# A change to a kernel

A Trainium2 kernel in Tile for eight cores. Each change is traced through the code before it is run; then its result is given, and at the end why.

## The inputs

From the reference program:

~~~python
D_MODEL = 1024
BATCH = 1
SEQ = 512
DEPTH = 2
D_MIX = D_MODEL
W_GROUP = D_MIX // 4
HEAD_DIM = 64
ROT_DIM = HEAD_DIM // 4
ROPE_THETA = 500000.0
Q_BLOCK = 128
EPS = 1e-6
DSA_HEADS = W_GROUP // HEAD_DIM
IDX_HEADS = 8
IDX_DIM = 32
IDX_ROT = IDX_DIM // 4
DSA_TOPK = 256
NSA_HEADS = W_GROUP // HEAD_DIM
CMP_LEN = 32
CMP_STRIDE = 16
SLC_BLOCK = 64
SLC_TOPN = 16
WINDOW = 512
CONV_WIDTH = 3
POOL_GROUPS = 4
POOL_WINDOWS = (2, 4, 8, 16)
POOL_CH = W_GROUP // POOL_GROUPS
D_IN = sum(w for _, w in IN_SPLITS)
kernel_name = "hybrid_parallel_dsa_nsa_conv_pool"
take_rows = jax.vmap(lambda a, i: a[i])
_drawn_inputs = setup_float32
def setup_float32(seed: int = 0) -> dict:
    key = jax.random.key(0)
    ks = jax.random.split(key, 11)
    f32 = jnp.float32
    x = jax.random.normal(ks[0], (BATCH, SEQ, D_MODEL), f32)
    norm_w = 1.0 + 0.1 * jax.random.normal(ks[1], (DEPTH, D_MODEL), f32)
    w_in = jax.random.normal(ks[2], (DEPTH, D_MODEL, D_IN), f32) * D_MODEL ** -0.5
    w_out = jax.random.normal(ks[3], (DEPTH, D_MIX, D_MODEL), f32) * D_MIX ** -0.5
    conv_w = jax.random.normal(ks[4], (DEPTH, CONV_WIDTH, W_GROUP), f32) * CONV_WIDTH ** -0.5
    pe_cmp = 0.02 * jax.random.normal(ks[5], (DEPTH, CMP_LEN, HEAD_DIM), f32)
    w_cmp_k = jax.random.normal(ks[6], (DEPTH, CMP_LEN * HEAD_DIM, HEAD_DIM), f32) * (CMP_LEN * HEAD_DIM) ** -0.5
    w_cmp_v = jax.random.normal(ks[7], (DEPTH, CMP_LEN * HEAD_DIM, HEAD_DIM), f32) * (CMP_LEN * HEAD_DIM) ** -0.5
    pool_w = jax.random.normal(ks[8], (DEPTH, POOL_GROUPS, POOL_CH, POOL_CH), f32) * POOL_CH ** -0.5
    pool_scale = 1.0 + 0.1 * jax.random.normal(ks[9], (DEPTH, W_GROUP), f32)
    final_norm_w = 1.0 + 0.1 * jax.random.normal(ks[10], (D_MODEL,), f32)
    return {"x": x, "norm_w": norm_w, "w_in": w_in, "w_out": w_out, "conv_w": conv_w,
            "pe_cmp": pe_cmp, "w_cmp_k": w_cmp_k, "w_cmp_v": w_cmp_v, "pool_w": pool_w,
            "pool_scale": pool_scale, "final_norm_w": final_norm_w}
def setup_float32(seed=0):
    import zlib
    import numpy as np
    out = dict(_drawn_inputs(seed))
    spreads = {}
    factors = {'pe_cmp': 8.0}
    for name, (base, spread) in spreads.items():
        noise = np.random.default_rng([zlib.crc32(name.encode()), seed]).standard_normal(out[name].shape)
        drawn = base * np.exp(spread * noise) if base else spread * noise
        out[name] = __import__('jax').numpy.asarray(drawn.astype(out[name].dtype))
    for name, factor in factors.items():
        out[name] = (out[name] * factor).astype(out[name].dtype)
    return out
def setup_inputs():
    return {k: jnp.asarray(v).astype(jnp.bfloat16) for k, v in setup_float32(0).items()}
~~~

## The kernel

This version passes the check below. Parts that the changes do not touch are left out, as marked.

~~~python
import ml_dtypes
import numpy as np
import concourse.bass as bass
from concourse import mybir
BF = mybir.dt.bfloat16
F32 = mybir.dt.float32
ALU = mybir.AluOpType
ACT = mybir.ActivationFunctionType
AX = mybir.AxisListType
GROUPS = [list(range(8))]
NEG = -1e30
EPS = 1e-6
L, D, T = 2, 1024, 512
CMP_N = 31
WINS = (2, 4, 8, 16)
NOSYNC = mybir.DependencyInfo(mybir.DependencyClass.NoSync, mybir.DependencyReason.DATA)
SYNC = mybir.DependencyInfo(mybir.DependencyClass.Sync, mybir.DependencyReason.DATA)
def input_shard_spec():
    return {}
BCOL, FCOL = {}, {}
def _layout(cols, widths):
    off = 0
# ... lines 23 to 27 left out
NB = NB0 + _layout({}, [])
# ... lines 29 to 33 left out
NB = _off
NF = _layout(FCOL, [("cs", 48), ("ccos", 32), ("csin", 32), ("winv", 4), ("swap", 128), ("corr", 128), ("pair", 128)])
def _tables():
    q, j = np.meshgrid(np.arange(4), np.arange(16), indexing="ij")
    f32 = np.zeros((8, 128, NF), np.float32)
    b16 = np.zeros((8, 128, NB), np.float32)
# ... lines 40 to 47 left out
    def put(tab, cols, c, name, off, val, rows=slice(None)):
        a = cols[name][0] + off
        tab[c, rows, a : a + val.shape[-1]] = val
    for c in range(8):
# ... lines 52 to 62 left out
        for ch in range(2):
# ... lines 64 to 80 left out
        for tl in range(2):
# ... lines 82 to 84 left out
            put(b16, BCOL, c, "cmpm", 32 * tl, np.tile(np.where(ok, 0, NEG), (4, 1)))
# ... lines 86 to 92 left out
    return f32, b16.astype(ml_dtypes.bfloat16)
def bc(ap, axis, n):
    v = ap.unsqueeze(axis)
    shape = list(v.shape)
    shape[axis] = n
    return v.to_broadcast(shape)
class Planner:
    def __init__(self):
        self.events, self.now, self.held, self.freed = {}, 0.0, set(), {}
    def mark(self, name):
        self.events[name] = self.now
    def unlock(self, name):
        self.held.remove(name)
        self.freed[name] = self.now
    def run(self, streams):
        free = {}
        live = [[0.0, rank, g, next(g, None)] for rank, g in enumerate(streams)]
        while True:
            best = None
            for st in live:
                want = st[3]
                if want is None:
                    continue
                if want[0] == "on":
                    if want[1] not in self.events:
                        continue
                    start = max(st[0], self.events[want[1]])
                elif want[0] == "at":
                    start = max(st[0], want[1])
                elif want[0] == "lock":
                    if want[1] in self.held:
                        continue
                    start = max(st[0], self.freed.get(want[1], 0.0))
                else:
                    start = max(st[0], free.get(want[0], 0.0))
                if best is None or (start, st[1]) < best[0]:
                    best = ((start, st[1]), st)
            if best is None:
                assert all(st[3] is None for st in live), [st[3] for st in live]
                return
            (start, _), st = best
            want = st[3]
            if want[0] in ("on", "at", "lock"):
                st[0] = start
                if want[0] == "lock":
                    self.held.add(want[1])
            else:
                free[want[0]] = start + want[1]
                st[0] = start + want[1] + 0.15
            self.now = st[0]
            st[3] = next(st[2], None)
def kernel(tc, ins, outs):
    nc = tc.nc
    out = outs[0]
    pid = nc.partition_id()
    tf, tb16 = _tables()
    f32_dram = nc.inline_tensor(tf)
# ... lines 150 to 154 left out
    ):
        def S(shape, dt, name, tag=None, bufs=1):
            return sb.tile(shape, dt, name=name, tag=tag or name.split("_")[0], bufs=bufs)
        def P(shape, dt, name, tag, bufs):
            return ps.tile(shape, dt, name=name, tag=tag, bufs=bufs)
        V, A, G, M = nc.vector, nc.scalar, nc.gpsimd, nc.tensor
        dma = nc.sync.dma_start
# ... lines 162 to 166 left out
        def after(d, *on):
            for o in on:
                tc.add_manual_dep(d.ins, o.ins.name, SYNC, reason="paced load")
        def behind(i, *on):
            for o in on:
                tc.add_manual_dep(i.ins, o.ins.name, NOSYNC, reason="issue order")
            return i
        xr = S([64, D], BF, "xr")
        xv = ins["x"].rearrange("b (q c j) d -> q (b c) j d", q=4, c=8)
        b16 = S([128, NB], BF, "b16")
        vrow = S([16, 128], BF, "vrow")
        wv = [ins["w_in"][l].rearrange("(k p) n -> p k n", p=128) for l in range(L)]
        wi_, wo, pw = [], [], []
        wc = S([128, 32, 128], BF, "wc")
        G.memset(wc[:], 0.0)
        for l in range(L):
            wi_.append(S([128, 8, 3380], BF, f"win{l}"))
            wo.append(S([128, 8, 1024], BF, f"wo{l}"))
            pw.append(S([128, 2, 128], BF, f"pw{l}"))
        vrow2 = S([16, 128], BF, "vrow2")
        perow = S([64, 128], BF, "perow")
        pev = ins["pe_cmp"].rearrange("l p d -> (l p) d")
        dma(out=b16[:, 0:NB0], in_=b16a_dram[:, :])
        dma(out=vrow[:], in_=ins["norm_w"].rearrange("l (k p) -> (l k) p", p=128))
        dma(out=wi_[0][:, 0:4, 256:680], in_=wv[0][:, 0:4, 256:680])
        for q in range(4):
            (nc.sync, nc.scalar)[q % 2].dma_start(out=xr[16 * q : 16 * q + 16, :], in_=xv[q, bass.ds(pid, 1)].rearrange("o j d -> (o j) d"))
        A.dma_start(out=vrow2[0:12, :], in_=ins["conv_w"].rearrange("l j (c p) -> (l j c) p", p=128))
        A.dma_start(out=vrow2[12:16, :], in_=ins["pool_scale"].rearrange("l (c p) -> (l c) p", p=128))
        A.dma_start(out=perow[:, 0:64], in_=pev)
        A.dma_start(out=perow[:, 64:128], in_=pev)
        for l in range(L):
            G.memset(pw[l][:], 0.0)
            for hf in range(2):
                A.dma_start(out=pw[l][64 * hf : 64 * hf + 64, :, 64 * hf : 64 * hf + 64],
                            in_=ins["pool_w"][l, hf::2].rearrange("g c d -> c g d"))
        bulk = []
        def load(dst, src, *on):
            d = dma(out=dst, in_=src)
            if len(bulk) >= 3:
                after(d, bulk[-3])
                behind(d, bulk[-1])
            after(d, *on)
            bulk.append(d)
        def load_w(l, a, b, *on):
            st = 4 if b - a > 300 else 8
            for k in range(0, 8, st):
                load(wi_[l][:, k : k + st, a:b], wv[l][:, k : k + st, a:b], *on)
        load(wi_[0][:, 4:8, 256:680], wv[0][:, 4:8, 256:680])
        dma(out=b16[:, NB0:NB], in_=b16b_dram[bass.ds(pid, 1)].rearrange("o p f -> (o p) f"))
        f32 = S([128, NF], F32, "f32")
        dma(out=f32[:], in_=f32_dram[bass.ds(pid, 1)].rearrange("o p f -> (o p) f"))
        load_w(0, 1192, 1588)
        load_w(0, 0, 256)
        load_w(0, 936, 1192)
        load_w(0, 680, 936)
        def B(name, off=0, n=None):
            a, b = BCOL[name]
            return b16[:, a + off : (b if n is None else a + off + n)]
        def F(name, off=0, n=None):
            a, b = FCOL[name]
            return f32[:, a + off : (b if n is None else a + off + n)]
        ident, ones = B("ident"), B("ones")
        E = {(0, 0): B("E", 0, 128), (1, 0): B("E", 128, 128), (1, 1): B("E", 256, 128)}
        cml = B("cml")
        vps = P([128, 16], BF, "vps", "tp", 1)
        M.transpose(vps[:], vrow[:], ident[0:16, 0:16])
        nwT = S([128, 16], F32, "nwT")
        V.tensor_copy(nwT[:], vps[:])
        xps = P([128, 8, 64], BF, "xps", "xo", 1)
        for k in range(8):
            M.transpose(xps[:, k, :], xr[:, 128 * k : 128 * k + 128], ident[0:64, 0:64])
        xsrc = xps[:]
        vec = S([128, 16], F32, "vec")
        peT = S([128, 64], BF, "peT")
        cdg, pwf, pwu = {}, {}, {}
        def early_tables():
            vps2 = P([128, 16], BF, "vps2", "big", 1)
            M.transpose(vps2[:], vrow2[:], ident[0:16, 0:16])
            V.tensor_copy(vec[:], vps2[:])
            for l in range(L):
                cdg[l] = S([128, 6, 128], BF, f"cdg{l}")
                pwf[l] = S([128, 2, 128], BF, f"pwf{l}")
                pwu[l] = S([128, 2, 128], BF, f"pwu{l}")
                for i in range(6):
                    V.tensor_scalar(out=cdg[l][:, i, :], in0=ident, scalar1=vec[:, 6 * l + i : 6 * l + i + 1], scalar2=None, op0=ALU.mult)
        def pool_tables():
            pps = P([128, 64], BF, "pps", "big", 1)
            M.transpose(pps[:], perow[:], ident[0:64, 0:64])
            V.tensor_copy(peT[:], pps[:])
            for l in range(L):
                for ch in range(2):
                    V.tensor_scalar(out=pwf[l][:, ch, :], in0=pw[l][:, ch, :], scalar1=F("winv", 2 * ch, 1), scalar2=None, op0=ALU.mult)
                    V.tensor_scalar(out=pwu[l][:, ch, :], in0=pw[l][:, ch, :], scalar1=F("winv", 2 * ch + 1, 1), scalar2=None, op0=ALU.mult)
        def rope(dst, src, c2, s2, H, half, rows, name, parts=None, eng=None):
            eng = eng or V
            m1 = S([rows, H, 2 * half], F32, f"m1{name}")
            m2 = S([rows, H, 2, half], F32, f"m2{name}")
            eng.tensor_tensor(out=m1[:], in0=src, in1=bc(c2, 1, H), op=ALU.mult)
            for i in range(2):
                eng.tensor_tensor(out=m2[:, :, i, :], in0=src[:, :, half * (1 - i) : half * (1 - i) + half],
                                in1=bc(s2[:, half * i : half * i + half], 1, H), op=ALU.mult)
            m2v = m2[:].rearrange("p h a d -> p h (a d)")
            for d, lo, hi in parts or ((dst, 0, H),):
                i = eng.tensor_tensor(out=d, in0=m1[:, lo:hi], in1=m2v[:, lo:hi], op=ALU.add)
            return i
        def gather(dst, src, pat, tag, **kw):
            with tc.collective(replica_groups=GROUPS, shared_outs=[dst], sems=1, stream=tag) as cc:
                cc.remote_dma_broadcast_einops(dst, src, remote_sem=cc.sems[0], repeat=pat, **kw)
                cc.wait_inc(cc.sems[0], 16, acquire=[dst])
# ... lines 277 to 282 left out
        for l in range(L):
# ... lines 284 to 292 left out
            if l == 0:
                early_tables()
            def proj(t, off, lo, hi, start, stop):
                for k in range(8):
                    M.matmul(t[:, off : off + hi - lo], lhsT=xw[:, k, :], rhs=w[:, k, lo:hi],
                             start=start and k == 0, stop=stop and k == 7)
            ms = P([64, 1], F32, n_("ms"), "tp", 1)
            for k in range(8):
                M.matmul(ms[:], lhsT=sq[:, k, :], rhs=ones[:, 0:1], start=k == 0, stop=k == 7)
            p0 = P([64, 512], F32, n_("p0"), "mm", 2)
            proj(p0, 0, 320, 680, True, True)
            lnr = S([64, 1], F32, n_("lnr"))
            r = S([64, 1], F32, n_("r"))
            A.activation(out=lnr[:], in_=ms[:], func=ACT.Ln, bias=epsc[0:64])
            A.activation(out=r[:], in_=lnr[:], func=ACT.Exp, scale=-0.5)
            r8 = S([64, 2], F32, n_("r8"))
            A.activation(out=r8[:, 0:1], in_=r[:], func=ACT.Copy, scale=0.125)
            A.activation(out=r8[:, 1:2], in_=r[:], func=ACT.Copy, scale=-1.0)
            rb = S([128, 64], F32, n_("rb"))
            hT = S([128, 8, 64], BF, n_("hT"))
            csr = S([64, 48], F32, n_("csr"))
            V.tensor_scalar(out=csr[:], in0=F("cs")[0:64], scalar1=r[:], scalar2=None, op0=ALU.mult)
            csq = S([64, 32], F32, n_("csq"))
            G.tensor_scalar(out=csq[:], in0=csr[:, 0:32], scalar1=0.125, scalar2=None, op0=ALU.mult)
            def rcopy(dst, src, s=None):
                A.activation(out=dst, in_=src, func=ACT.Copy, scale=r[:] if s is None else s)
            p1 = P([64, 512], F32, n_("p1"), "mm", 2)
            def proj1(ks):
                for k in ks:
                    for off, lo, hi in ((0, 1192, 1576), (384, 256, 320), (448, 1576, 1588)):
                        M.matmul(p1[:, off : off + hi - lo], lhsT=xw[:, k, :], rhs=w[:, k, lo:hi],
                                 start=k == 0 and off == 0, stop=k == 7 and off == 448)
            itok = S([64, 9, 32], BF, n_("itok"))
            idx9 = p0[:, 64:352].rearrange("p (h d) -> p h d", d=32)
# ... lines 327 to 337 left out
            X = S([64, 8, 16], BF, n_("X"))
            V.scalar_tensor_tensor(out=X[:], in0=bc(p0[:, 352:360], 2, 16), scalar=r[:], in1=bc(B("eq16")[0:64], 1, 8),
                                   op0=ALU.mult, op1=ALU.mult)
            qips = P([32, 8, 64], BF, n_("qips"), "big", 1)
            for h in range(8):
                M.transpose(qips[:, h, :], itok[:, h, :], ident[0:64, 0:64])
            qiT = S([32, 4, 8, 16], BF, n_("qiT"))
            V.tensor_copy(qiT[:], qips[:].rearrange("p h (q r) -> p q h r", q=4))
            msb = P([128, 64], F32, n_("msb"), "big", 1)
            for k in range(8):
                M.matmul(msb[:], lhsT=ones, rhs=sq[:, k, :], start=k == 0, stop=k == 7)
            proj1(range(3, 8))
            A.activation(out=rb[:], in_=msb[:], func=ACT.Ln, bias=epsc[:])
            A.activation(out=rb[:], in_=rb[:], func=ACT.Exp, scale=-0.5)
            wps = P([128, 4], F32, n_("wps"), "tp", 1)
            M.matmul(wps[:], lhsT=X[:].rearrange("p h r -> p (h r)"), rhs=B("ind")[0:64], start=True, stop=True)
            wcol = S([128, 4], F32, n_("wcol"))
            V.tensor_copy(wcol[:], wps[:])
            wsel = S([128, 4, 32], BF, n_("wsel"))
            for q in (3, 2, 1):
                G.tensor_scalar(out=wsel[:, q, :], in0=B("et", 32 * (q % 2), 32), scalar1=wcol[:, q : q + 1], scalar2=None, op0=ALU.mult)
            if l == 0:
                pool_tables()
            scw = P([128, 256], F32, n_("scw"), "oT", 1)
            scp = scw[:]
            for ln in range(0, 128, 32):
                M.matmul(scp[ln : ln + 32, :], lhsT=ident[:, ln : ln + 32], rhs=cml, start=True, stop=ln == 64,
                         tile_position=(0, ln))
            ktok = S([64, 384], BF, n_("ktok"))
            G.memset(ktok[:, 192:256], 0.0)
            k3 = p1[:, 128:512].rearrange("p (h d) -> p h d", d=128)
            kt3 = ktok[:, 0:192].rearrange("p (h d) -> p h d", d=64)
            rcopy(kt3[:, :, 16:64], k3[:, :, 16:64])
            rope(kt3[:, :, 0:16], k3[:, :, 0:16], csr[:, 0:16], csr[:, 16:32], 3, 8, 64, n_("k"))
            rcopy(ktok[:, 256:384], p1[:, 0:128])
            rcopy(vtok[:, 64:192].rearrange("p (s d) -> p s d", d=64), k3[:, 0:2, 64:128])
            gcl = S([64, 12], F32, n_("gcl"))
            V.tensor_scalar(out=gcl[:], in0=p1[:, 448:460], scalar1=r8[:, 1:2], scalar2=80.0, op0=ALU.mult, op1=ALU.min)
            p2 = P([64, 512], F32, n_("p2"), "mm", 2)
            kps = P([128, 3, 64], BF, n_("kps"), "big", 1)
            for s in range(3):
                M.transpose(kps[:, s, :], ktok[:, 128 * s : 128 * s + 128], ident[0:64, 0:64])
            kmine = S([128, 192], BF, n_("kmine"))
            V.tensor_copy(kmine[:], kps[:].rearrange("p s t -> p (s t)"))
            kall = S([128, 8, 192], BF, n_("kall"))
            vall = S([128, 4, 192], BF, n_("vall"))
            gather(kall[:], kmine[:], "R p f -> S p R f", "k")
            gather(vall[:], vtok[:], "R (q j) f -> S (R j) q f", "v", sizes={"q": 4})
            proj(p2, 256, 936, 1192, True, True)
            q8 = p2[:].rearrange("p (h d) -> p h d", d=64)
            qa = S([64, 4, 64], BF, n_("qa"))
            qb = S([64, 4, 2, 64], BF, n_("qb"))
            rcopy(qb[:, :, 0, 16:64], q8[:, 4:8, 16:64], r8[:, 0:1])
            rope(qb[:, :, 0, 0:16], q8[:, 4:8, 0:16], csq[:, 0:16], csq[:, 16:32], 4, 8, 64, n_("q"))
            G.tensor_copy(qb[:, :, 1, :], qb[:, :, 0, :])
            V.tensor_tensor(out=hT[:], in0=xw[:], in1=bc(rb[:], 1, 8), op=ALU.mult)
            def keysT(lo, hi, s, nq):
                return kall[lo:hi, :, 64 * s : 64 * s + 64].rearrange("p r (q j) -> p q r j", j=16)[:, 0:nq]
            kiq = kiall[:].rearrange("p r (q j) -> p q r j", j=16)
            lgs = {}
            for q in (3, 2, 1):
                nk = 128 * (q + 1)
                lgs[q] = P([128, 512], F32, n_(f"lg{q}"), "mm" if q == 1 else "S", 2)
                M.matmul(lgs[q][:, 0:nk], lhsT=qiT[:, q].rearrange("p h r -> p (h r)"), rhs=kiq[:, 0 : q + 1], start=True, stop=True)
            for q in (3, 2, 1):
                nk = 128 * (q + 1)
                rl = S([128, 512], BF, n_(f"rl{q}"), "rl", 2)
                if q != 2:
                    A.activation(out=rl[:, 0:nk], in_=lgs[q][:, 0:nk], func=ACT.Relu)
                else:
                    V.tensor_scalar(out=rl[:, 0:nk], in0=lgs[q][:, 0:nk], scalar1=0.0, scalar2=None, op0=ALU.max)
                for half in range(2 if q > 1 else 1):
                    ln = 64 * half + 32 * (q // 2)
                    n = min(nk - 256 * half, 256)
                    M.matmul(scp[ln : ln + 32, 0:n], lhsT=wsel[:, q, :], rhs=rl[:, 256 * half : 256 * half + n],
                             start=False, stop=q == 1 or q == 2, tile_position=(0, ln))
            sc = S([128, 256], F32, n_("sc"))
            A.copy(sc[:], scp)
            load_w(l, 1588, 1844, kie)
            for a in (1844, 2868, 2356):
                load_w(l, a, a + 512)
            load(wc[0:64, :, 0:64], ins["w_cmp_k"][l].rearrange("(p d) e -> d p e", d=64))
            load(wc[64:128, :, 64:128], ins["w_cmp_v"][l].rearrange("(p d) e -> d p e", d=64))
            for a in (4, 6, 2, 0):
                load(wo[l][:, a : a + 2], ins["w_out"][l, 128 * a : 128 * a + 256].rearrange("(k p) n -> p k n", p=128))
            if l == 0:
                load_w(1, 256, 680)
                load_w(1, 1192, 1588)
                load_w(1, 0, 256)
                load_w(1, 936, 1192)
                load_w(1, 680, 936)
            if last:
                fnw2 = S([128, 512], BF, "fnw2")
                for h in range(2):
                    dma(out=fnw2[64 * h : 64 * h + 64, :],
                        in_=ins["final_norm_w"][512 * h : 512 * h + 512].unsqueeze(0).to_broadcast([64, 512]))
            plan = Planner()
            mark, unlock = plan.mark, plan.unlock
            at = dict(cd=7.0, wc=10.0, wo=16.0)
            selb = S([128, 256], BF, n_("selb"))
            def th_sel():
                srt = S([128, 128], F32, n_("srt"))
                wk = [S([128, 256], F32, n_("wk0")), S([128, 256], F32, n_("wk1"))]
                cur = scw
                for i in range(16):
                    yield "D", 0.335
                    V.max(out=srt[:, 8 * i : 8 * i + 8], in_=cur[:])
                    if i < 15:
                        yield "D", 0.335
                        V.match_replace(out=wk[i % 2][:], in_to_replace=srt[:, 8 * i : 8 * i + 8], in_values=cur[:], imm_value=-3e38)
                        cur = wk[i % 2]
                    if i == 0:
                        mark("scw")
                yield "lock", "big"
                yield "PE", 0.45
                swp = P([128, 128], F32, n_("swp"), "big", 1)
                M.matmul(swp[:], lhsT=F("swap"), rhs=srt[:], start=True, stop=True)
                mg = S([128, 128], F32, n_("mg"))
                thr = S([128, 1], F32, n_("thr"))
                yield "D", 0.2
                V.tensor_tensor(out=mg[:], in0=srt[:], in1=swp[:, ::-1], op=ALU.max)
                unlock("big")
                yield "D", 0.2
                V.tensor_reduce(out=thr[:], in_=mg[:], axis=AX.X, op=ALU.min)
                yield "D", 0.26
                V.tensor_scalar(out=selb[:], in0=sc[:], scalar1=thr[:], scalar2=NEG, op0=ALU.is_lt, op1=ALU.mult)
                mark("selb")
            qaT = S([64, 2, 4, 32], BF, n_("qaT"))
            qbT = S([128, 2, 4, 32], BF, n_("qbT"))
            gcol = S([128, 2, 3], F32, n_("gcol"))
            def th_q():
                yield "lock", "tp"
                yield "PE", 0.2
                qps = P([128, 4, 64], BF, n_("qpsb"), "tp", 1)
                for h in range(4):
                    M.transpose(qps[:, h, :], qb[:, h].rearrange("p a d -> p (a d)"), ident[0:64, 0:64])
                yield "A", 0.26
                A.copy(qbT[:], qps[:].rearrange("p h (t r) -> p t h r", t=2))
                mark("qb")
                unlock("tp")
                gsg = S([64, 12], BF, n_("gsg"))
                ge = S([64, 12], F32, n_("ge"))
                yield "A", 0.3
                sigmoid_tail(gsg[:], ge[:], gcl[:])
                yield "lock", "tp"
                yield "PE", 0.1
                gps = P([128, 2, 3], F32, n_("gps"), "tp", 1)
                for t in range(2):
                    for h in range(4):
                        M.matmul(gps[32 * h : 32 * h + 32, t, :], lhsT=ident[0:64, 32 * t : 32 * t + 32],
                                 rhs=gsg[:, 3 * h : 3 * h + 3], start=True, stop=True)
                yield "A", 0.06
                A.copy(gcol[:], gps[:])
                unlock("tp")
                yield "PE", 1.0
                proj(p2, 0, 0, 256, True, True)
                yield "A", 0.3
                rcopy(qa[:, :, 16:64], q8[:, 0:4, 16:64], r8[:, 0:1])
                yield "D", 0.6
                rope(qa[:, :, 0:16], q8[:, 0:4, 0:16], csq[:, 0:16], csq[:, 16:32], 4, 8, 64, n_("qx"))
                yield "lock", "tp"
                yield "PE", 0.2
                qps = P([128, 4, 64], BF, n_("qpsa"), "tp", 1)
                for h in range(4):
                    M.transpose(qps[0:64, h, :], qa[:, h, :], ident[0:64, 0:64])
                yield "A", 0.26
                A.copy(qaT[:], qps[0:64].rearrange("p h (t r) -> p t h r", t=2))
                mark("qa")
                unlock("tp")
            kcT = S([64, 32], BF, n_("kcT"))
            vct = S([32, 64], BF, n_("vct"))
            def th_cmp():
                yield "at", at["wc"]
                yield "lock", "tp"
# ... lines 512 to 547 left out
            def projT(dst, i, c0, n):
                for k in range(8):
                    M.matmul(dst[:, i, :], lhsT=w[:, k, c0 : c0 + 128], rhs=hT[:, k, :], start=i == 0 and k == 0, stop=i == n - 1 and k == 7)
# ... lines 551 to 553 left out
            def th_gates():
                for part, cols in ((0, [1588, 1716, 680, 808]), (1, [2612, 2740, 3124, 3252])):
                    if part:
                        yield "at", at["cd"]
                    yield "lock", "big"
                    pg = P([128, 4, 64], F32, n_(f"pg{part}"), "big", 1)
                    for i, c0 in enumerate(cols):
                        yield "PE", 0.35
                        projT(pg, i, c0, 4)
                    s4 = slice(4 * part, 4 * part + 4)
                    yield "A", 0.26
                    A.copy(gx[:, s4], pg[:])
                    yield "A", 0.3
                    A.activation(out=gt[:, s4], in_=pg[:], func=ACT.Relu, bias=c80[:])
                    unlock("big")
                    yield "A", 0.3
                    A.activation(out=gt[:, s4], in_=gt[:, s4], func=ACT.Exp, scale=-1.0, bias=c80[:])
                    yield "A", 0.3
                    A.activation(out=gt[:, s4], in_=gt[:, s4], func=ACT.Ln, bias=1.0)
                    yield "A", 0.3
                    A.activation(out=gt[:, s4], in_=gt[:, s4], func=ACT.Exp, scale=-1.0)
                    yield "P", 0.6
                    G.tensor_tensor(out=sg[:, s4], in0=gt[:, s4], in1=gx[:, s4], op=ALU.mult)
                    mark("sg%d" % part)
            mixC = S([128, 2, 64], BF, n_("mixC"))
            mixD = S([128, 2, 64], BF, n_("mixD"))
            def th_cd():
                yield "at", at["cd"]
                yield "lock", "big"
                pc = P([128, 8, 64], F32, n_("pc"), "big", 1)
                for i, c0 in enumerate([2100, 2228, 2356, 2484, 2868, 2996, 1844, 1972]):
                    yield "PE", 0.35
                    projT(pc, i, c0, 8)
                ccx = S([128, 8, 64], F32, n_("ccx"), "xres")
                yield "A", 0.48
                A.copy(ccx[:], pc[:])
                unlock("big")
                umine = S([128, 4, 4, 16], BF, n_("umine"))
                uv = umine[:].rearrange("p q s j -> p s q j")
# ... lines 593 to 632 left out
                for ch in range(2):
                    yield "D", 0.13
                    V.scalar_tensor_tensor(out=mixD[:, ch, :], in0=t2[:, ch, :], scalar=vec[:, 12 + 2 * l + ch : 13 + 2 * l + ch],
                                           in1=sg[:, 6 + ch, :], op0=ALU.mult, op1=ALU.mult)
                mark("cd")
                unlock("tp")
            def causal(t, mr):
                return [(256 * h, 256, E[(t, h)], mr) for h in range(t + 1)]
            def branch(nm, t, lhsT, rhs, nk, masks, gate, v, acc, floor=False, late=None):
                sp = P([128, 512], F32, n_(f"sp{nm}"), "S", 2)
                yield "PE", 0.3 + 1.1 * nk / 512
                M.matmul(sp[:, 0:nk], lhsT=lhsT, rhs=rhs, start=True, stop=False)
                for i, (off, wid, ml, mr) in enumerate(masks):
                    M.matmul(sp[:, off : off + wid], lhsT=ml, rhs=mr, start=False, stop=late is None and i == len(masks) - 1)
                if late:
                    yield "on", "selb"
                    yield "PE", 0.3
                    for i, (off, wid, ml, mr) in enumerate(late):
                        M.matmul(sp[:, off : off + wid], lhsT=ml, rhs=mr, start=False, stop=i == len(late) - 1)
                nb = S([128, 1], F32, n_(f"nb{nm}"))
                yield "D", 0.07 + 0.53 * nk / 512
                V.tensor_reduce(out=nb[:], in_=sp[:, 0:nk], axis=AX.X, op=ALU.max, negate=True)
                if floor:
                    yield "P", 0.17
                    G.tensor_scalar(out=nb[:], in0=nb[:], scalar1=-NEG / 10, scalar2=None, op0=ALU.min)
                pr = S([128, nk], BF, n_(f"pr{nm}"), "pr", 2)
                sm = S([128, 1], F32, n_(f"sm{nm}"))
                yield "A", 0.25 + 0.41 * nk / 512
                A.activation(out=pr[:], in_=sp[:, 0:nk], func=ACT.Exp, bias=nb[:], accum_out=sm[:])
                rc = S([128, 1], F32, n_(f"rc{nm}"))
                yield "D", 0.07
                if floor:
                    V.tensor_scalar(out=sm[:], in0=sm[:], scalar1=1e-30, scalar2=None, op0=ALU.max)
                V.reciprocal(rc[:], sm[:])
                dg = S([128, 128], BF, n_(f"dg{nm}"), "dg", 3)
                if late:
                    yield "D", 0.16
                    V.tensor_scalar(out=dg[:], in0=ident, scalar1=rc[:], scalar2=None, op0=ALU.mult)
                else:
                    yield "P", 0.42
                    G.tensor_scalar(out=dg[:], in0=ident, scalar1=rc[:], scalar2=gate, op0=ALU.mult, op1=ALU.mult)
                nch = max(nk // 128, 1)
                kw = min(nk, 128)
                pt = P([128, 4, 128], F32, n_(f"pt{nm}"), "mm", 2)
                yield "PE", 0.1 * nch
                for c in range(nch):
                    M.matmul(pt[0:kw, c, :], lhsT=pr[:, kw * c : kw * c + kw], rhs=dg[:], start=True, stop=True)
                pb = S([128, 4, 128], BF, n_(f"pb{nm}"), "pb", 2)
                if late and nch == 4:
                    yield "A", 0.26
                    A.copy(pb[:, 0:2, :], pt[:, 0:2, :])
                    V.tensor_copy(pb[:, 2:4, :], pt[:, 2:4, :])
                else:
                    yield "A", 0.05 + 0.42 * nch / 4
                    A.copy(pb[0:kw, 0:nch, :], pt[0:kw, 0:nch, :])
                if late:
                    yield "on", "mixB"
                    if accA[0] is None:
                        accA[0] = P([128, 2, 64], F32, n_("oA"), "oT", 1)
                yield "PE", 0.1 * nch
                for c in range(nch):
                    pv = pb[0:kw, c, :].rearrange("k (a b r) -> k a b r", a=2, b=2)
                    acc[1] += 1
                    for par in range(2):
                        M.matmul(acc[0][64 * par : 64 * par + 64, :, 32 * t : 32 * t + 32], lhsT=v(c), rhs=pv[:, :, par, :],
                                 start=acc[1] == 1, stop=acc[1] == acc[2])
                if acc[1] == acc[2]:
                    mark(acc[3])
# ... lines 701 to 710 left out
            dsa = lambda t: branch(f"a{t}", t, qaT[:, t], keysT(0, 64, 1, 2 * t + 2), 256 * (t + 1), causal(t, cml), None,
                                   lambda c: vall[:, c, 0:64], accA, late=causal(t, selb[:]))
            def th_lane(first, t):
                yield "on", "scw"
                yield "on", "qb"
                if accB[0] is None:
                    accB[0] = P([128, 2, 64], F32, n_("oB"), "oT", 1)
                yield from first(0)
                yield from first(1)
                yield "on", "kc"
                yield from cmp(t)
                yield "on", "qa"
                yield from dsa(t)
            def th_mixB():
                yield "on", "oB"
                yield "on", "sg0"
                yield "D", 0.2
                V.tensor_tensor(out=mixB[:], in0=accB[0][:], in1=sg[:, 0:2], op=ALU.mult)
                mark("mixB")
# ... lines 730 to 733 left out
            def oproj(c, mix, fin):
                if last:
                    for h in range(2):
                        M.matmul(xob[0][64 * h : 64 * h + 64, :], lhsT=mix, rhs=wo[l][:, c, 512 * h : 512 * h + 512],
                                 start=False, stop=fin, tile_position=(0, 64 * h))
                else:
                    for d in range(8):
                        M.matmul(xob[0][:, 64 * d : 64 * d + 64], lhsT=wo[l][:, c, 128 * d : 128 * d + 128], rhs=mix,
                                 start=False, stop=fin and d == 7)
            def th_out():
                yield "A", 0.5
                A.copy(xhi[:], xsf)
                if last:
                    xres = S([128, 512], F32, n_("xres"))
                    yield "A", 0.5
                    A.copy(xres[:], xsf)
                    yield "P", 1.1
                    G.tensor_tensor(out=xlo[:], in0=xres[:], in1=xhi[:], op=ALU.subtract)
                xob[0] = P([128, 512], F32, n_("xo"), "xo", 1)
                yield "PE", 0.6
                if last:
                    for i, part in enumerate((xhi, xlo)):
                        for k in range(8):
                            h = k // 4
                            M.matmul(xob[0][64 * h : 64 * h + 64, 128 * (k % 4) : 128 * (k % 4) + 128], lhsT=part[:, 64 * k : 64 * k + 64],
                                     rhs=ident, start=i == 0 and k % 4 == 0, stop=False, tile_position=(0, 64 * h))
                else:
                    M.matmul(xob[0][:], lhsT=ident, rhs=xhi[:], start=True, stop=False)
                yield "at", at["wo"]
                yield "on", "cd"
                for c, mix in ((4, mixC), (5, mixC), (6, mixD), (7, mixD)):
                    yield "PE", 0.4
                    oproj(c, mix[:, c % 2, :], False)
                yield "on", "mixB"
                for c in (2, 3):
                    yield "PE", 0.4
                    oproj(c, mixB[:, c % 2, :], False)
                yield "on", "oA"
                yield "on", "sg0"
                yield "D", 0.2
                V.tensor_tensor(out=mixA[:], in0=accA[0][:], in1=sg[:, 2:4], op=ALU.mult)
                yield "PE", 0.8
                for c in range(2):
                    oproj(c, mixA[:, c, :], c == 1)
            plan.run([th_sel(), th_q(), th_lane(slc, 0), th_lane(win, 1), th_cmp(), th_cd(), th_gates(), th_mixB(), th_out()])
            ms_.__exit__(None, None, None)
            xo = xob[0]
            xsrc = xo[:].rearrange("p (k r) -> p k r", k=8)
        sqf = S([128, 512], BF, "sqf", "sq")
        ss = S([128, 1], F32, "ss")
        A.activation(out=sqf[:], in_=xo[:], func=ACT.Square, accum_out=ss[:])
# ... lines 785 to 787 left out
        A.activation(out=rf[:], in_=msf[:], func=ACT.Ln, bias=epsc[:])
        A.activation(out=rf[:], in_=rf[:], func=ACT.Exp, scale=-0.5)
# ... lines 790 to 803 left out
~~~

## The check

Each version is built for the chip and then run in the instruction-level simulator with its race detector on. The run must end, and the outputs must be finite and agree with the reference within bounds. A version can fail by a data race, a semaphore race, a deadlock, NaN or inf, wrong values, a read of memory that it has not written, or a refusal by the build. The simulator fills memory that was never written with NaN and refuses most reads of bytes that still belong to an earlier tile. Tile gives a tile its slot at its first write; tiles of one tag take their slots in the order in which the code first writes them, while other ready work may be reordered; a deadlock over slots is found when the kernel is built.

## Change 1, to the kernel above

~~~diff
--- before.py
+++ after.py
@@ -104,7 +104,7 @@
     def unlock(self, name):
         self.held.remove(name)
         self.freed[name] = self.now
-    def run(self, streams):
+    def run(self, streams, keep_warm):
         free = {}
         live = [[0.0, rank, g, next(g, None)] for rank, g in enumerate(streams)]
         while True:
@@ -137,6 +137,8 @@
                 if want[0] == "lock":
                     self.held.add(want[1])
             else:
+                if want[0] == "PE" and start > free.get("PE", start) + 0.4:
+                    keep_warm(int((start - free["PE"]) / 0.25))
                 free[want[0]] = start + want[1]
                 st[0] = start + want[1] + 0.15
             self.now = st[0]
@@ -189,17 +191,9 @@
         dma(out=b16[:, 0:NB0], in_=b16a_dram[:, :])
         dma(out=vrow[:], in_=ins["norm_w"].rearrange("l (k p) -> (l k) p", p=128))
         dma(out=wi_[0][:, 0:4, 256:680], in_=wv[0][:, 0:4, 256:680])
-        for q in range(4):
-            (nc.sync, nc.scalar)[q % 2].dma_start(out=xr[16 * q : 16 * q + 16, :], in_=xv[q, bass.ds(pid, 1)].rearrange("o j d -> (o j) d"))
+        xd = A.dma_start(out=xr[:].rearrange("(q j) d -> q j d", q=4), in_=xv[:, bass.ds(pid, 1)].rearrange("q o j d -> q (o j) d"))
         A.dma_start(out=vrow2[0:12, :], in_=ins["conv_w"].rearrange("l j (c p) -> (l j c) p", p=128))
         A.dma_start(out=vrow2[12:16, :], in_=ins["pool_scale"].rearrange("l (c p) -> (l c) p", p=128))
-        A.dma_start(out=perow[:, 0:64], in_=pev)
-        A.dma_start(out=perow[:, 64:128], in_=pev)
-        for l in range(L):
-            G.memset(pw[l][:], 0.0)
-            for hf in range(2):
-                A.dma_start(out=pw[l][64 * hf : 64 * hf + 64, :, 64 * hf : 64 * hf + 64],
-                            in_=ins["pool_w"][l, hf::2].rearrange("g c d -> c g d"))
         bulk = []
         def load(dst, src, *on):
             d = dma(out=dst, in_=src)
@@ -217,9 +211,16 @@
         f32 = S([128, NF], F32, "f32")
         dma(out=f32[:], in_=f32_dram[bass.ds(pid, 1)].rearrange("o p f -> (o p) f"))
         load_w(0, 1192, 1588)
+        load_w(0, 936, 1192)
         load_w(0, 0, 256)
-        load_w(0, 936, 1192)
         load_w(0, 680, 936)
+        dma(out=perow[:, 0:64], in_=pev)
+        dma(out=perow[:, 64:128], in_=pev)
+        for l in range(L):
+            G.memset(pw[l][:], 0.0)
+            for hf in range(2):
+                dma(out=pw[l][64 * hf : 64 * hf + 64, :, 64 * hf : 64 * hf + 64],
+                    in_=ins["pool_w"][l, hf::2].rearrange("g c d -> c g d"))
         def B(name, off=0, n=None):
             a, b = BCOL[name]
             return b16[:, a + off : (b if n is None else a + off + n)]
@@ -229,10 +230,18 @@
         ident, ones = B("ident"), B("ones")
         E = {(0, 0): B("E", 0, 128), (1, 0): B("E", 128, 128), (1, 1): B("E", 256, 128)}
         cml = B("cml")
+        def keep_warm(n):
+            if n:
+                d = P([128, 512], F32, f"warm{len(warmed)}", "mmB", 1)
+                warmed.append(d)
+                for _ in range(n):
+                    M.matmul(d[:, 0:256], lhsT=ident, rhs=b16[:, 0:256], start=True, stop=True)
+        warmed = []
         vps = P([128, 16], BF, "vps", "tp", 1)
         M.transpose(vps[:], vrow[:], ident[0:16, 0:16])
         nwT = S([128, 16], F32, "nwT")
         V.tensor_copy(nwT[:], vps[:])
+        keep_warm(26)
         xps = P([128, 8, 64], BF, "xps", "xo", 1)
         for k in range(8):
             M.transpose(xps[:, k, :], xr[:, 128 * k : 128 * k + 128], ident[0:64, 0:64])
@@ -253,11 +262,11 @@
         def pool_tables():
             pps = P([128, 64], BF, "pps", "big", 1)
             M.transpose(pps[:], perow[:], ident[0:64, 0:64])
-            V.tensor_copy(peT[:], pps[:])
+            A.copy(peT[:], pps[:])
             for l in range(L):
                 for ch in range(2):
-                    V.tensor_scalar(out=pwf[l][:, ch, :], in0=pw[l][:, ch, :], scalar1=F("winv", 2 * ch, 1), scalar2=None, op0=ALU.mult)
-                    V.tensor_scalar(out=pwu[l][:, ch, :], in0=pw[l][:, ch, :], scalar1=F("winv", 2 * ch + 1, 1), scalar2=None, op0=ALU.mult)
+                    G.tensor_scalar(out=pwf[l][:, ch, :], in0=pw[l][:, ch, :], scalar1=F("winv", 2 * ch, 1), scalar2=None, op0=ALU.mult)
+                    G.tensor_scalar(out=pwu[l][:, ch, :], in0=pw[l][:, ch, :], scalar1=F("winv", 2 * ch + 1, 1), scalar2=None, op0=ALU.mult)
         def rope(dst, src, c2, s2, H, half, rows, name, parts=None, eng=None):
             eng = eng or V
             m1 = S([rows, H, 2 * half], F32, f"m1{name}")
@@ -296,10 +305,12 @@
                 for k in range(8):
                     M.matmul(t[:, off : off + hi - lo], lhsT=xw[:, k, :], rhs=w[:, k, lo:hi],
                              start=start and k == 0, stop=stop and k == 7)
+            if l == 0:
+                keep_warm(4)
             ms = P([64, 1], F32, n_("ms"), "tp", 1)
             for k in range(8):
                 M.matmul(ms[:], lhsT=sq[:, k, :], rhs=ones[:, 0:1], start=k == 0, stop=k == 7)
-            p0 = P([64, 512], F32, n_("p0"), "mm", 2)
+            p0 = P([64, 512], F32, n_("p0"), "mmA", 1)
             proj(p0, 0, 320, 680, True, True)
             lnr = S([64, 1], F32, n_("lnr"))
             r = S([64, 1], F32, n_("r"))
@@ -316,7 +327,7 @@
             G.tensor_scalar(out=csq[:], in0=csr[:, 0:32], scalar1=0.125, scalar2=None, op0=ALU.mult)
             def rcopy(dst, src, s=None):
                 A.activation(out=dst, in_=src, func=ACT.Copy, scale=r[:] if s is None else s)
-            p1 = P([64, 512], F32, n_("p1"), "mm", 2)
+            p1 = P([64, 512], F32, n_("p1"), "mmB", 1)
             def proj1(ks):
                 for k in ks:
                     for off, lo, hi in ((0, 1192, 1576), (384, 256, 320), (448, 1576, 1588)):
@@ -342,13 +353,14 @@
             for h in range(8):
                 M.transpose(qips[:, h, :], itok[:, h, :], ident[0:64, 0:64])
             qiT = S([32, 4, 8, 16], BF, n_("qiT"))
-            V.tensor_copy(qiT[:], qips[:].rearrange("p h (q r) -> p q h r", q=4))
             msb = P([128, 64], F32, n_("msb"), "big", 1)
             for k in range(8):
                 M.matmul(msb[:], lhsT=ones, rhs=sq[:, k, :], start=k == 0, stop=k == 7)
             proj1(range(3, 8))
+            V.tensor_copy(qiT[:], qips[:].rearrange("p h (q r) -> p q h r", q=4))
             A.activation(out=rb[:], in_=msb[:], func=ACT.Ln, bias=epsc[:])
             A.activation(out=rb[:], in_=rb[:], func=ACT.Exp, scale=-0.5)
+            V.tensor_tensor(out=hT[:], in0=xw[:], in1=bc(rb[:], 1, 8), op=ALU.mult)
             wps = P([128, 4], F32, n_("wps"), "tp", 1)
             M.matmul(wps[:], lhsT=X[:].rearrange("p h r -> p (h r)"), rhs=B("ind")[0:64], start=True, stop=True)
             wcol = S([128, 4], F32, n_("wcol"))
@@ -356,8 +368,6 @@
             wsel = S([128, 4, 32], BF, n_("wsel"))
             for q in (3, 2, 1):
                 G.tensor_scalar(out=wsel[:, q, :], in0=B("et", 32 * (q % 2), 32), scalar1=wcol[:, q : q + 1], scalar2=None, op0=ALU.mult)
-            if l == 0:
-                pool_tables()
             scw = P([128, 256], F32, n_("scw"), "oT", 1)
             scp = scw[:]
             for ln in range(0, 128, 32):
@@ -373,32 +383,17 @@
             rcopy(vtok[:, 64:192].rearrange("p (s d) -> p s d", d=64), k3[:, 0:2, 64:128])
             gcl = S([64, 12], F32, n_("gcl"))
             V.tensor_scalar(out=gcl[:], in0=p1[:, 448:460], scalar1=r8[:, 1:2], scalar2=80.0, op0=ALU.mult, op1=ALU.min)
-            p2 = P([64, 512], F32, n_("p2"), "mm", 2)
-            kps = P([128, 3, 64], BF, n_("kps"), "big", 1)
-            for s in range(3):
-                M.transpose(kps[:, s, :], ktok[:, 128 * s : 128 * s + 128], ident[0:64, 0:64])
-            kmine = S([128, 192], BF, n_("kmine"))
-            V.tensor_copy(kmine[:], kps[:].rearrange("p s t -> p (s t)"))
-            kall = S([128, 8, 192], BF, n_("kall"))
-            vall = S([128, 4, 192], BF, n_("vall"))
-            gather(kall[:], kmine[:], "R p f -> S p R f", "k")
-            gather(vall[:], vtok[:], "R (q j) f -> S (R j) q f", "v", sizes={"q": 4})
-            proj(p2, 256, 936, 1192, True, True)
-            q8 = p2[:].rearrange("p (h d) -> p h d", d=64)
-            qa = S([64, 4, 64], BF, n_("qa"))
-            qb = S([64, 4, 2, 64], BF, n_("qb"))
-            rcopy(qb[:, :, 0, 16:64], q8[:, 4:8, 16:64], r8[:, 0:1])
-            rope(qb[:, :, 0, 0:16], q8[:, 4:8, 0:16], csq[:, 0:16], csq[:, 16:32], 4, 8, 64, n_("q"))
-            G.tensor_copy(qb[:, :, 1, :], qb[:, :, 0, :])
-            V.tensor_tensor(out=hT[:], in0=xw[:], in1=bc(rb[:], 1, 8), op=ALU.mult)
-            def keysT(lo, hi, s, nq):
-                return kall[lo:hi, :, 64 * s : 64 * s + 64].rearrange("p r (q j) -> p q r j", j=16)[:, 0:nq]
+            if l == 0:
+                pool_tables()
             kiq = kiall[:].rearrange("p r (q j) -> p q r j", j=16)
             lgs = {}
             for q in (3, 2, 1):
                 nk = 128 * (q + 1)
-                lgs[q] = P([128, 512], F32, n_(f"lg{q}"), "mm" if q == 1 else "S", 2)
+                lgs[q] = P([128, 512], F32, n_(f"lg{q}"), *(("mmB", 1) if q == 1 else ("S", 2)))
                 M.matmul(lgs[q][:, 0:nk], lhsT=qiT[:, q].rearrange("p h r -> p (h r)"), rhs=kiq[:, 0 : q + 1], start=True, stop=True)
+            kps = P([128, 3, 64], BF, n_("kps"), "big", 1)
+            for s in range(3):
+                M.transpose(kps[:, s, :], ktok[:, 128 * s : 128 * s + 128], ident[0:64, 0:64])
             for q in (3, 2, 1):
                 nk = 128 * (q + 1)
                 rl = S([128, 512], BF, n_(f"rl{q}"), "rl", 2)
@@ -411,21 +406,27 @@
                     n = min(nk - 256 * half, 256)
                     M.matmul(scp[ln : ln + 32, 0:n], lhsT=wsel[:, q, :], rhs=rl[:, 256 * half : 256 * half + n],
                              start=False, stop=q == 1 or q == 2, tile_position=(0, ln))
+            kmine = S([128, 192], BF, n_("kmine"))
+            V.tensor_copy(kmine[:], kps[:].rearrange("p s t -> p (s t)"))
+            kall = S([128, 8, 192], BF, n_("kall"))
+            vall = S([128, 4, 192], BF, n_("vall"))
+            gather(kall[:], kmine[:], "R p f -> S p R f", "k")
+            gather(vall[:], vtok[:], "R (q j) f -> S (R j) q f", "v", sizes={"q": 4})
             sc = S([128, 256], F32, n_("sc"))
             A.copy(sc[:], scp)
-            load_w(l, 1588, 1844, kie)
-            for a in (1844, 2868, 2356):
-                load_w(l, a, a + 512)
+            def keysT(lo, hi, s, nq):
+                return kall[lo:hi, :, 64 * s : 64 * s + 64].rearrange("p r (q j) -> p q r j", j=16)[:, 0:nq]
+            if l == 0:
+                load_w(0, 1588, 1844, kie)
+                for a in (1844, 2868, 2356):
+                    load_w(0, a, a + 512)
             load(wc[0:64, :, 0:64], ins["w_cmp_k"][l].rearrange("(p d) e -> d p e", d=64))
             load(wc[64:128, :, 64:128], ins["w_cmp_v"][l].rearrange("(p d) e -> d p e", d=64))
             for a in (4, 6, 2, 0):
                 load(wo[l][:, a : a + 2], ins["w_out"][l, 128 * a : 128 * a + 256].rearrange("(k p) n -> p k n", p=128))
             if l == 0:
-                load_w(1, 256, 680)
-                load_w(1, 1192, 1588)
-                load_w(1, 0, 256)
-                load_w(1, 936, 1192)
-                load_w(1, 680, 936)
+                for a, b in ((256, 680), (1192, 1588), (936, 1192), (0, 256), (1588, 1844), (680, 936), (1844, 2356), (2868, 3380), (2356, 2868)):
+                    load_w(1, a, b)
             if last:
                 fnw2 = S([128, 512], BF, "fnw2")
                 for h in range(2):
@@ -433,7 +434,7 @@
                         in_=ins["final_norm_w"][512 * h : 512 * h + 512].unsqueeze(0).to_broadcast([64, 512]))
             plan = Planner()
             mark, unlock = plan.mark, plan.unlock
-            at = dict(cd=7.0, wc=10.0, wo=16.0)
+            at = dict(cd=9.0, wc=12.0, wo=16.0) if l == 0 else dict(cd=2.0, wc=4.0, wo=10.0)
             selb = S([128, 256], BF, n_("selb"))
             def th_sel():
                 srt = S([128, 128], F32, n_("srt"))
@@ -466,6 +467,21 @@
             qbT = S([128, 2, 4, 32], BF, n_("qbT"))
             gcol = S([128, 2, 3], F32, n_("gcol"))
             def th_q():
+                plan.held.add("mmA")
+                p2 = P([64, 512], F32, n_("p2"), "mmA", 1)
+                q8 = p2[:].rearrange("p (h d) -> p h d", d=64)
+                qa = S([64, 4, 64], BF, n_("qa"))
+                qb = S([64, 4, 2, 64], BF, n_("qb"))
+                yield "PE", 0.9
+                proj(p2, 256, 936, 1192, True, True)
+                yield "A", 0.3
+                rcopy(qb[:, :, 0, 16:64], q8[:, 4:8, 16:64], r8[:, 0:1])
+                yield "PE", 0.9
+                proj(p2, 0, 0, 256, True, True)
+                yield "D", 0.6
+                rope(qb[:, :, 0, 0:16], q8[:, 4:8, 0:16], csq[:, 0:16], csq[:, 16:32], 4, 8, 64, n_("q"))
+                yield "P", 0.34
+                G.tensor_copy(qb[:, :, 1, :], qb[:, :, 0, :])
                 yield "lock", "tp"
                 yield "PE", 0.2
                 qps = P([128, 4, 64], BF, n_("qpsb"), "tp", 1)
@@ -475,6 +491,11 @@
                 A.copy(qbT[:], qps[:].rearrange("p h (t r) -> p t h r", t=2))
                 mark("qb")
                 unlock("tp")
+                yield "A", 0.3
+                rcopy(qa[:, :, 16:64], q8[:, 0:4, 16:64], r8[:, 0:1])
+                yield "D", 0.6
+                rope(qa[:, :, 0:16], q8[:, 0:4, 0:16], csq[:, 0:16], csq[:, 16:32], 4, 8, 64, n_("qx"))
+                unlock("mmA")
                 gsg = S([64, 12], BF, n_("gsg"))
                 ge = S([64, 12], F32, n_("ge"))
                 yield "A", 0.3
@@ -489,12 +510,6 @@
                 yield "A", 0.06
                 A.copy(gcol[:], gps[:])
                 unlock("tp")
-                yield "PE", 1.0
-                proj(p2, 0, 0, 256, True, True)
-                yield "A", 0.3
-                rcopy(qa[:, :, 16:64], q8[:, 0:4, 16:64], r8[:, 0:1])
-                yield "D", 0.6
-                rope(qa[:, :, 0:16], q8[:, 0:4, 0:16], csq[:, 0:16], csq[:, 16:32], 4, 8, 64, n_("qx"))
                 yield "lock", "tp"
                 yield "PE", 0.2
                 qps = P([128, 4, 64], BF, n_("qpsa"), "tp", 1)
@@ -558,7 +573,7 @@
                     yield "lock", "big"
                     pg = P([128, 4, 64], F32, n_(f"pg{part}"), "big", 1)
                     for i, c0 in enumerate(cols):
-                        yield "PE", 0.35
+                        yield "PE", 0.24
                         projT(pg, i, c0, 4)
                     s4 = slice(4 * part, 4 * part + 4)
                     yield "A", 0.26
@@ -582,7 +597,7 @@
                 yield "lock", "big"
                 pc = P([128, 8, 64], F32, n_("pc"), "big", 1)
                 for i, c0 in enumerate([2100, 2228, 2356, 2484, 2868, 2996, 1844, 1972]):
-                    yield "PE", 0.35
+                    yield "PE", 0.24
                     projT(pc, i, c0, 8)
                 ccx = S([128, 8, 64], F32, n_("ccx"), "xres")
                 yield "A", 0.48
@@ -640,7 +655,7 @@
                 return [(256 * h, 256, E[(t, h)], mr) for h in range(t + 1)]
             def branch(nm, t, lhsT, rhs, nk, masks, gate, v, acc, floor=False, late=None):
                 sp = P([128, 512], F32, n_(f"sp{nm}"), "S", 2)
-                yield "PE", 0.3 + 1.1 * nk / 512
+                yield "PE", 0.2 + 0.6 * nk / 512
                 M.matmul(sp[:, 0:nk], lhsT=lhsT, rhs=rhs, start=True, stop=False)
                 for i, (off, wid, ml, mr) in enumerate(masks):
                     M.matmul(sp[:, off : off + wid], lhsT=ml, rhs=mr, start=False, stop=late is None and i == len(masks) - 1)
@@ -673,7 +688,8 @@
                     G.tensor_scalar(out=dg[:], in0=ident, scalar1=rc[:], scalar2=gate, op0=ALU.mult, op1=ALU.mult)
                 nch = max(nk // 128, 1)
                 kw = min(nk, 128)
-                pt = P([128, 4, 128], F32, n_(f"pt{nm}"), "mm", 2)
+                yield "lock", "mmA"
+                pt = P([128, 4, 128], F32, n_(f"pt{nm}"), "mmA", 1)
                 yield "PE", 0.1 * nch
                 for c in range(nch):
                     M.matmul(pt[0:kw, c, :], lhsT=pr[:, kw * c : kw * c + kw], rhs=dg[:], start=True, stop=True)
@@ -685,6 +701,7 @@
                 else:
                     yield "A", 0.05 + 0.42 * nch / 4
                     A.copy(pb[0:kw, 0:nch, :], pt[0:kw, 0:nch, :])
+                unlock("mmA")
                 if late:
                     yield "on", "mixB"
                     if accA[0] is None:
@@ -775,7 +792,7 @@
                 yield "PE", 0.8
                 for c in range(2):
                     oproj(c, mixA[:, c, :], c == 1)
-            plan.run([th_sel(), th_q(), th_lane(slc, 0), th_lane(win, 1), th_cmp(), th_cd(), th_gates(), th_mixB(), th_out()])
+            plan.run([th_sel(), th_q(), th_cd(), th_cmp(), th_lane(slc, 0), th_lane(win, 1), th_gates(), th_mixB(), th_out()], keep_warm)
             ms_.__exit__(None, None, None)
             xo = xob[0]
             xsrc = xo[:].rearrange("p (k r) -> p k r", k=8)
~~~

### Trace

1. Hunks, in diff order.
 - `Planner.run` gains `keep_warm`, called before a "PE" slot after a modelled gap above 0.4.
 - `xr` is loaded by one DMA on A instead of four; `perow` and `pw` loads move to sync; layer 0 weight loads swap order.
 - `keep_warm(n)` writes a never-read PSUM tile, tag `mmB`; 26 matmuls go before `xps`, 4 before layer 0's `ms`.
 - `pool_tables` uses A and G instead of V, and is called later.
 - Tag `mm` with 2 slots becomes `mmA` (p0, p2, pt) and `mmB` (p1, lg1, warm), one slot each.
 - The copy `qiT` from `qips` moves below `msb` and `proj1`; `hT` moves up.
 - `kps`, `kmine` and both gathers move; `p2`, `qa`, `qb` move into `th_q`.
 - Layer 1's remaining weights load during layer 0; planner times, costs and ranks change; `pt` gains a lock.

2. `xr`: the destination is `xr[:].rearrange("(q j) d -> q j d", q=4)`, shape [4,16,1024], steps 16 rows, 1 row, 1 element. The source `xv[:, bass.ds(pid, 1)]` becomes [4,16,1024] after `q o j d -> q (o j) d`, since o is 1. Partition 16q+j receives token (q, c=pid, j): q=0 gives 0..15, q=2 gives 32..47, q=3 gives 48..63, as the old loop did. Is the partition split legal? The Trainium skill's DMA page warns that a non-leading SBUF dim stepping whole partitions mis-addresses. Here the first two destination dims are adjacent and exact: 4 steps of 16 rows containing 16 steps of one row are the single run [row,64]. Folded, dim 0 steps one row and nothing mis-addresses; unfolded, j=1 would land 2048 bytes along partition 16q. No printed line shows the folding, so this stays the one open place.

3. PSUM space: tp 1, xo 1, big 1, S 2, oT 1, mmA 1, mmB 1 are 8 banks, where before mm had 2. Printed users of `mm` are p0, p1, p2, lg1 and pt, and all are renamed. Part of `th_cmp` and some other lines are left out, so a hidden user cannot be excluded or assumed.

4. Warm tiles: `M.matmul(d[:, 0:256], lhsT=ident, rhs=b16[:, 0:256])` has K=128, M=128, N=256 fp32, 1 KiB of a 2 KiB bank. `b16` is written by two DMAs, both coded before the first call, so even a short NB0 reads only loaded columns. Each has `start=True`, so nothing accumulates. Does an unread tile keep its slot? Its accessors are only its matmuls, so the release follows them. Order in mmB for layer 0: warm0, warm1, p1, lg1, planner warms. p1's readers (ktok, rope, vtok, gcl) precede lg1; lg1's reader is the q=1 Relu, before the planner. Layer 1's p1 follows the last warm. No use is waiting on a later mmB tile.

5. Planner count: the trigger is a gap above 0.4, so `int(gap / 0.25)` is at least 1. With no earlier PE entry `free.get("PE", start) + 0.4` is above start and nothing happens. This closes.

6. `qips` and `msb` share `big`, one slot, and the copy out of `qips` now follows `msb` in the code. Do they block each other? `msb`'s first matmul needs `qips` released; the release needs `V.tensor_copy(qiT[:], qips[:]...)`; that copy needs only the eight transposes. V's printed earlier work needs p0 and r, never msb. `hT`, which needs rb and so msb, comes after the copy. The copy is ready work that can pass the stalled PE write, so there is no cycle and the slot is not overwritten early. The next `big` tiles are pps (freed by `A.copy(peT...)`), then kps (freed by kmine's copy), both complete before the planner.

7. `hT`: it reads xw and rb after both rb activations; its readers `projT` run in the planner. `qiT` is written before the lg matmuls. Closed by the emission order.

8. `pool_tables`: G takes `pw`, the fp32 scalar from `F("winv")` and writes `pwf`/`pwu`, all SBUF. The only PSUM read, pps, is on A, which may read PSUM. `perow` and `pw` are loaded by DMAs coded before the call, with the memset before the pw loads; Tile orders these. `peT` and the pw tables are made before the planner starts.

9. p2 in `th_q`: the second `proj(p2, 0, 0, 256, True, True)` starts a group in the bank before rope reads columns 256..511. The first group is already complete. Does its data survive? The skill's PSUM page says first_mm clears bits over the bank, not data, and unwritten columns stay readable. The first half is never accumulated again, so no sum is lost. A's and V's reads against PE's writes are in one tile, which Tile serialises by bank. The writes qb → `G.tensor_copy(qb[:, :, 1, :]...)` → qpsb transposes are in order; G touches SBUF only.

10. mmA lock: `plan.held.add("mmA")` runs at `th_q`'s first `next(g)`, while `live` is built, before any lane reaches a lock. p2's last reader is rope "qx", after which `unlock("mmA")` is called. The first `pt` follows. In `branch`, lock, pt matmuls, copies out (both A and V in the late case with `nch == 4`), then unlock; the late wait on mixB comes after unlock. So one pt is complete in the code before the next. Can the planner stick? `th_q` holds mmA while asking for tp; printed tp holders do not ask for mmA. Lanes asking for mmA hold no other lock. `th_cd` releases big before its left-out part; that part is not judged. Lane ranks change no event name.

11. S, pb, pr: two lanes keep at most two live sp, pr and pb, matching their two slots; dg has three. accA's first write follows mixB's read of accB. These close as the lanes run one branch each.

12. Weights: layer 1's nine ranges join into 0..3380 with no hole; layer 0 has 256–680, 1192–1588, 936–1192, 0–256, 680–936 and the four later ranges, likewise complete. `load` still chains on bulk[-3] and bulk[-1]; layer 1's `wc` load waits for layer 0's readers, which depend on no later load.

13. Gathers: kmine is written before the k gather, vtok before the v gather; `keysT` is defined before its users in the planner. `q8`, `qa`, `qb` have no printed use outside `th_q`.

14. Weighing: no certain fault emerged. The riskiest new access is the `xr` DMA; its split partition dims describe exactly [row,64], which keeps the addresses right. The qips/msb order is second, closed by the copy depending only on the transposes. The forecast is a pass, with wrong values or a refusal from the `xr` pattern as the main residue.

Verdict before the run: it passes the check (chance of passing: 70 in 100).

### Result

The version read memory that it had not written, or went out of bounds.

~~~text
concourse.bass_interp.WorkerFailure: Worker process crashed during simulation: 1 (exit code 1), 2 (exit code 1), 3 (exit code 1), 4 (exit code 1), 5 (exit code 1), 7 (exit code 1), 8 (exit code 1)
Worker 1 raised ValueError: xr_115: access pattern [[16384, 4], [1, 16384]] at element offset 0, with 2-byte elements, spans bytes [0, 32768) of each partition, counted from the tensor's first byte there, but the tensor's bytes there are [0, 2048). On trn2 a run past the end does not wrap into the next partition: it lands on whatever is allocated after the tensor in the same one. Keep the access inside the tensor, or allocate one tensor that covers the whole range
(The other workers' errors are in this exception's `raised`, and on stderr.)
~~~

## Trying a fix

Step 2 raised this case but judged the other reading the right one. Worker 1's message is about `xr_115`. The changed `A.dma_start` views the destination as `xr[:].rearrange("(q j) d -> q j d", q=4)`. The pattern is [[16384, 4], [1, 16384]]: q steps 16 rows of 1024 elements, and the 16 rows of j have folded with d instead of with q. That run counts as bytes along one partition: 16384 elements of 2 bytes give [0, 32768), while a row of `xr` holds [0, 2048). The partition must come from dim 0 in steps of one row, as the Trainium skill's DMA page says. In `xv` the q blocks lie 128 tokens apart, so q and j cannot become one source dim either. Each q therefore needs its own copy into `xr[16 * q : 16 * q + 16, :]`. All four can stay on A, where the change put the load.

~~~diff
--- before.py
+++ after.py
@@ -192,5 +192,6 @@
         dma(out=vrow[:], in_=ins["norm_w"].rearrange("l (k p) -> (l k) p", p=128))
         dma(out=wi_[0][:, 0:4, 256:680], in_=wv[0][:, 0:4, 256:680])
-        xd = A.dma_start(out=xr[:].rearrange("(q j) d -> q j d", q=4), in_=xv[:, bass.ds(pid, 1)].rearrange("q o j d -> q (o j) d"))
+        for q in range(4):
+            A.dma_start(out=xr[16 * q : 16 * q + 16, :], in_=xv[q, bass.ds(pid, 1)].rearrange("o j d -> (o j) d"))
         A.dma_start(out=vrow2[0:12, :], in_=ins["conv_w"].rearrange("l j (c p) -> (l j c) p", p=128))
         A.dma_start(out=vrow2[12:16, :], in_=ins["pool_scale"].rearrange("l (c p) -> (l c) p", p=128))
~~~

Each destination is now 16 partitions in dim 0 and 1024 elements along each, so no access passes byte 2048, and the four copies fill all 64 partitions. The slices are those of the passing version; only the queue of q=0 and q=2 differs. No tile or tag is added. The run had reached simulation, so PSUM space and slot order were already accepted. What remains is a race or wrong values hidden behind the early stop, which the trace does not suggest. A pass is likely. Chance of passing: 88 in 100.

The patched version passed the check.

The run confirms the addressing fault and its cure: each of the four copies now steps one row in dim 0. It was not run on a chip. The patch adds no ordering and gives up only the single-DMA form of the `xr` load, which stays on A. "Each q therefore needs its own copy" claims more than was shown: a destination `xr[:]` with the source kept in separate dims was not tried. The words "in steps of one row, as the Trainium skill's DMA page says" are also too strict: that page says only that the partition comes from dim 0, and the one-row step is the SBUF page's rule for the operands of compute engines. The message objects to the run past byte 2048, not to the 16-row step of dim 0.

## Why change 1 failed

The deciding rule is on the DMA page of the Trainium skill: the SBUF side takes its partition from dim 0 only, and later steps run inside that partition's row. Before the change, each destination `xr[16 * q : 16 * q + 16, :]` stepped one row in dim 0. A chip would be harmed too: by that rule, row 0 of each group would land in its partition and the other 15 rows would miss theirs, in whatever follows the tensor.

The trace in hindsight. Step 2 found the right rule and worked out the unfolded placement, but claimed that "the first two destination dims are adjacent and exact" and are "the single run [row,64]". It left that place open, and step 14 closed it without new evidence: "its split partition dims describe exactly [row,64], which keeps the addresses right".

No printed line supports that folding. The `rearrange` makes q the leading dim, and j and d are contiguous as well, so a folding could join those instead, as it did. Even with no folding, j would be a later dim that steps whole rows, which the rule forbids. Step 2's sentence "Partition 16q+j receives token (q, c=pid, j)" is therefore false for every j above 0.

Step 14's residue named wrong values or a refusal from this pattern, the right place but not an access out of bounds. The patched version changed only that load and passed, so the check found no second fault behind it.

To carry over. When the SBUF side of a DMA, load or store, has its partition dim split with `rearrange`, check that only dim 0 of that side's pattern steps partitions; a later dim that steps a row runs past the tensor's bytes in the same partition.
